# A change to a kernel

A Trainium2 kernel in raw Bass. Each change is traced through the code before it is run; then its result is given, and at the end why.

## The inputs

From the reference program:

~~~python
D_MODEL = 1024
BATCH = 1
SEQ = 256
DEPTH = 2
D_MIX = D_MODEL
HG_WIDTH = D_MIX // 2
HG_HEAD_DIM = 128
HG_HEADS = HG_WIDTH // HG_HEAD_DIM
HG_CHUNK = 64
NSA_WIDTH = D_MIX - HG_WIDTH
NSA_HEAD_DIM = 64
NSA_HEADS = NSA_WIDTH // NSA_HEAD_DIM
NSA_KV_GROUPS = 2
NSA_HPG = NSA_HEADS // NSA_KV_GROUPS
CMP_BLOCK = 32
CMP_STRIDE = 16
CMP_HIDDEN = 128
SLC_BLOCK = 64
SLC_TOPK = 16
SLC_LOCAL = 2
WINDOW = 512
Q_BLOCK = 64
N_BUCKETS = 32
MAX_DISTANCE = 128
D_FF = ((8 * D_MODEL // 3 + 255) // 256) * 256
ALPHA = (2.0 * DEPTH) ** 0.25
BETA = (8.0 * DEPTH) ** -0.25
KV_W = NSA_KV_GROUPS * NSA_HEAD_DIM
SPLIT_SIZES = (HG_WIDTH, HG_WIDTH, HG_WIDTH, HG_WIDTH, NSA_WIDTH, KV_W, KV_W, KV_W, KV_W, KV_W, KV_W, 3 * NSA_HEADS)
D_IN = sum(SPLIT_SIZES)
NEG = -1e30
BIG = 1e9
N_HEADS = 16
HEAD_DIM = 64
A_HEADS = 8
B_HEADS = 8
MOBA_BLOCK = 256
MOBA_TOPK = 3
MOBA_Q_CHUNK = 64
IDX_HEADS = 16
IDX_DIM = 64
DSA_TOPK_MAX = 256
DSA_Q_CHUNK = 128
REL_BUCKETS = 32
D_FF_2 = 2816
def setup_inputs(seed=0):
    out = dict(first_inputs(seed))
    for name, value in second_inputs(seed + 1).items():
        if name != "x":
            out[name + "_2"] = value
    return out
def setup_inputs(seed=0):
    import zlib
    import numpy as np
    out = dict(_drawn_inputs(seed))
    spreads = {}
    factors = {'hg_norm_w': 5.1,
     'cmp_pos_k': 33.812,
     'cmp_pos_v': 7.783,
     'rel_bias': 3.712,
     'idx_k_norm_2': 3.413,
     'ffn_norm_2': 2.725,
     'conv_b_2': 2.748,
     'final_norm_2': 8.002}
    for name, (base, spread) in spreads.items():
        noise = np.random.default_rng([zlib.crc32(name.encode()), seed]).standard_normal(out[name].shape)
        drawn = base * np.exp(spread * noise) if base else spread * noise
        out[name] = jnp.asarray(drawn.astype(out[name].dtype))
    for name, factor in factors.items():
        out[name] = (out[name] * factor).astype(out[name].dtype)
    return out
~~~

## The kernel

This version passes the check below. Parts that the changes do not touch are left out, as marked.

~~~python
from contextlib import ExitStack
import numpy as np
import concourse.bass as bass
from concourse import mybir
ALU = mybir.AluOpType
ACT = mybir.ActivationFunctionType
AX_X = mybir.AxisListType.X
F32 = mybir.dt.float32
F32R = mybir.dt.float32r
U8 = mybir.dt.uint8
P = 128
S = 256
NT = S // P
D = 1024
KT = D // P
DFF = 2816
FT = DFF // P
LAYERS = 4
PIECES = 2 * NT
TILE = 2048
SLOTS = 3
PARTS = 3
HSLOTS = 6
HEAD = 2
# ... lines 25 to 27 left out
HG_HEADS = 4
HEADS = 16
DH = 64
NC = 15
NCP = 16
CMP_KT = 16
NEG = -1e30
TAKEN = -2e30
# ... lines 36 to 41 stand in the diff
LBUFS = 3
HALVES = [0, 128, 64, 32, 16, 8, 4, 2, 1]
TRI = S + P
def projections(l):
    if l < 2:
        return ["hi0", "hi1", "hf0", "hf1", "hq0", "hq1", "kcvc", "nq0", "nq1", "w1k", "w1v", "kskw",
                "hg0", "hg1", "vsvw"]
# ... lines 49 to 53 left out
def ffn_order():
    order = []
    for r in range(FT // 2):
# ... lines 57 to 70 left out
def bank_order(closing=False):
    uses = [(0, "hi0"), (0, "hi1"), ("cmpbias",), ("biasrow",)]
    for l in range(LAYERS):
        def attention():
            out = []
            for s, t, _ in attention_steps():
                out += [(l, "S", s)] if s is not None else []
                out += [(l, "T", t)] if t is not None else []
            return out
        if l < 2:
            names = projections(l)
# ... lines 82 to 96 stand in the diff
        if l < LAYERS - 1:
            uses += behind_norm(4 if end == 3 else end, [(l + 1, name) for name in projections(l + 1)[:HEAD]],
                                closing)
    return uses
def index_heads(j):
    return range(3 * j, min(3 * j + 3, 16))
def behind_norm(n, heads, closing):
    first, second = [[(n, "xT", tt, q) for q in range(2)] for tt in range(NT)]
    return first + (second + heads if closing else heads + second)
def tail(l, kind):
    last = 3 if kind == "out" else FT // 2 - 1
    return [(l, f"{kind}{j}") for j in range(last - TAIL + 1, last + 1)]
# ... lines 109 to 111 left out
    return key[1] in ("w1k", "w1v")
POOL_AFTER = ["kcvc", "nq1", "kskw", "hg0"]
def turned(key):
    return key[1:2] in (("xT",), ("oT",), ("hoT",))
def build(nc, a):
    stream = stream_order()
    tile_no = {key: i for i, key in enumerate(stream)}
    full_no = {key: i for i, key in enumerate(bank_order(closing=True))}
    bank_no = {key: i for i, key in enumerate(bank_order())}
# ... lines 121 to 126 stand in the diff
    with ExitStack() as ctx:
        def sb(name, shape, dt=F32):
            return ctx.enter_context(nc.sbuf_tensor(name, shape, dt))
        def sem(name):
            return ctx.enter_context(nc.semaphore(name))
        bank = ctx.enter_context(nc.psum_tensor("bank", [P, 8, 512], F32))
        raw = sb("raw", [P, SLOTS, TILE])
        w_hi = sb("w_hi", [P, PARTS, TILE], F32R)
        w_lo = sb("w_lo", [P, PARTS, TILE], F32R)
        x = sb("x", [P, NT, D])
        res = sb("res", [P, NT, D])
        a_hi = sb("a_hi", [P, KT, S], F32R)
        a_lo = sb("a_lo", [P, KT, S], F32R)
        gains = sb("gains", [P, 2, D])
        bias_t = sb("bias_t", [P, 24, S])
        lbuf = sb("lbuf", [P, LBUFS, TRI])
        pT = sb("pT", [P, 2, TRI])
        ident = sb("ident", [P, P])
# ... lines 145 to 147 left out
        cmp_on = sb("cmp_on", [P, NT, NC])
# ... lines 149 to 152 left out
        gnorm = sb("gnorm", [P, 2, P])
# ... lines 154 to 157 left out
        conv_col = sb("conv_col", [P, 2, 2 * FT, 4])
# ... lines 159 to 197 left out
        o_hg = [dec[0][:, 0:512], dec[0][:, 512:1024]]
# ... lines 199 to 237 left out
        scratch = nc.dram_tensor("bias_rows", (24, REV), F32, kind="Internal").ap()
        tile_loaded = [sem(f"tile_loaded{i}") for i in range(SLOTS)]
# ... lines 240 to 251 left out
        bank_drained = [sem(f"bank_drained{i}") for i in range(RING)]
        consts_in = sem("consts_in")
# ... lines 254 to 259 stand in the diff
        act_step = sem("act_step")
        dve_step = sem("dve_step")
# ... lines 262 to 285 left out
        mix_done = sem("mix_done")
# ... lines 287 to 311 left out
        def wait_drained(eng, key):
            eng.wait_ge(bank_drained[bank_no[key] % RING], bank_no[key] // RING + 1)
        def drained(key):
            return bank_drained[bank_no[key] % RING], 1
# ... lines 316 to 322 left out
        def wait_used(eng, key):
            l, name = key
            kind = name.rstrip("0123456789")
            number = int(name[len(kind):] or 0)
            if kind in ("out", "down"):
                if number == {"out": 3, "down": FT // 2 - 1}[kind]:
                    eng.wait_ge(acc_full, (2 * l + (kind == "down") + 1) * PIECES)
                else:
                    eng.wait_ge(rows_used, l * (3 + FT // 2 - 1) + number + 1 + 3 * (kind == "down"))
            elif kind == "up":
                wait_full(eng, (l, "up" if number >= HEAD else "head", number))
# ... lines 334 to 349 left out
        def split_high(act, i):
            key = split_tiles[i]
            t = tile_no[key]
            act.wait_ge(tile_loaded[t % SLOTS], 16 * (t // SLOTS + 1))
            if i >= PARTS:
                wait_used(act, split_tiles[i - PARTS])
# ... lines 356 to 362 left out
        def take_rest(eng, i, done):
            t = tile_no[split_tiles[i]]
            for h in range(2):
                eng.wait_ge(w_hi_done, 2 * i + h + 1)
                eng.tensor_tensor(w_lo[:, i % PARTS, half_tile(h)], raw[:, t % SLOTS, half_tile(h)],
                                  w_hi[:, i % PARTS, half_tile(h)].bitcast(F32), ALU.subtract).then_inc(done, 1)
        def split_low(dve, i):
            if i not in on_pool:
                take_rest(dve, i, w_lo_done)
        def split_low_pool(pool, i):
            take_rest(pool, i, w_lo_pool)
        def split_behind(eng, key, split):
            i = split_no[key] + PARTS
            if i < len(split_tiles):
                split(eng, i)
        def turned_high(act, key, part):
            wait_full(act, key)
            act.activation(part, bank_of(key).rearrange("p (i t) -> p i t", i=4), ACT.Copy).then_inc(a_hi_done, 1)
        def turned_low(dve, key, part, high):
            dve.wait_ge(a_hi_done, turned_no[key] + 2)
            dve.tensor_tensor(part, bank_of(key).rearrange("p (i t) -> p i t", i=4), high.bitcast(F32),
                              ALU.subtract).then_inc(*drained(key))
# ... lines 385 to 404 left out
        LEVELS_AFTER = {"nq0": [0, 1], "nq1": [2], "hid": [3], "kskw": [4], "gt": [5], "hg0": [6], "hg1": [7],
# ... lines 406 to 415 left out
        def _(sp):
            def load(i):
                if i >= SLOTS:
                    old = stream[i - SLOTS]
                    if unsplit(old):
                        wait_used(sp, old)
                    else:
                        wait_split(sp, split_no[old])
                sp.dma_start(raw[:, i % SLOTS, :], a["stream"][i]).then_inc(tile_loaded[i % SLOTS], 16)
            sp.dma_start(xT0, a["xT"]).then_inc(x_in, 16)
            for i in range(SLOTS):
                load(i)
            for dst, name in ((one_hot_c, "one_hot_c"), (rel_c, "rel_c"), (one_hot[0:BUCKETS, :], "one_hot"),
                              (rel[0:BUCKETS, :], "rel"), (off_row[0:24, :], "off_row"),
                              (cmp_off[:, :, :], "cmp_off"), (mask_in, "hg_mask"), (lb[:, :, :], "lb"),
                              (w_gate_in, "w_gate")):
                sp.dma_start(dst, a[name]).then_inc(start_in, 16)
# ... lines 433 to 455 stand in the diff
                n = bank_no[key]
                if n >= RING:
                    pe.wait_ge(bank_drained[n % RING], n // RING)
                return bank_of(key)
            def close_bank(ins):
                ins.then_inc(bank_full, 1)
            def weights(key):
                i = split_no[key]
                wait_split(pe, i)
                return w_hi[:, i % PARTS, :], w_lo[:, i % PARTS, :]
# ... lines 466 to 470 left out
            def channel_tile(key, use=None):
                b = open_bank(use or key)
                w = [part.rearrange("p (k c) -> p k c", k=KT) for part in weights(key)]
                for c in range(2):
                    for k in range(KT):
                        mm = products(b[:, c * S:(c + 1) * S], [part[:, k, c * P:(c + 1) * P] for part in w],
                                      (a_hi[:, k, :], a_lo[:, k, :]), k == 0, k == KT - 1)
                close_bank(mm)
            def tokens(b, key, tt, norm=None):
                w = [part.rearrange("p (k c) -> p k c", k=KT) for part in weights(key)]
                t = slice(tt * P, (tt + 1) * P)
                for k in range(KT):
                    if norm is not None and k % 4 == 0:
                        wait_drained(pe, (norm, "xT", tt, k // 4))
                    mm = products(b[:, tt * S:(tt + 1) * S], (a_hi[:, k, t], a_lo[:, k, t]),
                                  [part[:, k, :] for part in w], k == 0, k == KT - 1)
                return mm
# ... lines 488 to 499 left out
            def few_channels(key, w, n):
                b = open_bank(key)
                for k in range(KT):
                    mm = products(b[0:n, 0:S], [part[:, k, :] for part in w], (a_hi[:, k, :], a_lo[:, k, :]),
                                  k == 0, k == KT - 1)
                close_bank(mm)
            def turn_few(key, rows, n):
                b = open_bank(key)
                for tt in range(NT):
                    mm = pe.transpose(b[:, tt * n:(tt + 1) * n], rows[:, tt * P:(tt + 1) * P], ident[0:n, 0:n])
# ... lines 510 to 512 left out
            def project(l, name):
                (token_tile if token_major(name) else channel_tile)((l, name))
            def x_transposes(n, tt):
                for q in range(2):
                    b = open_bank((n, "xT", tt, q))
                    pe.wait_ge(normed, normed_by(n, tt, q))
                    for i in range(4):
                        c = (4 * q + i) * P
                        mm = pe.transpose(b[:, i * P:(i + 1) * P], (x if n < 3 else res)[:, tt, c:c + P], ident[:, :])
                    close_bank(mm)
            def level(l, v):
                half = HALVES[v]
                if l * NLEV + v >= 2:
                    pe.wait_ge(picked, l * NLEV + v - 1)
                if v == 0:
                    if l == 1:
                        pe.wait_ge(acc_drained, 2 * PIECES)
                    pe.wait_ge(k_done, l + 1)
                    wait_drained(pe, (l, "hq1"))
                    lhs, rhs = k_t, q_t
                else:
                    pe.wait_ge(level_done, l * (NLEV - 1) + v)
                    lhs = rhs = lev[v % 2]
                out = level_banks(v)
                for h in range(HG_HEADS):
                    if half == P:
                        mm = pe.matmul(out[:, h * P:(h + 1) * P], lhs[:, h * S:h * S + P],
                                       rhs[:, h * S + P:(h + 1) * S], start=True, stop=True)
                        continue
                    for st in range(NT):
                        c = h * S + st * P
                        mm = pe.matmul(out[:, c:c + P], lhs[:, c:c + P], rhs[:, c:c + P], start=True, stop=True)
                mm.then_inc(product_done, 1)
            def attention(l):
                for s, t, v in attention_steps():
                    if s is not None:
                        half, h, q, k, _, _, _ = attn_io(l, s)
                        b = open_bank((l, "S", s))
                        pe.matmul(b[:, 0:S], q[:, P:S], k, start=True, stop=True)
                        close_bank(pe.matmul(b[:, S:TRI], q[:, 0:P], k[:, 0:P], start=True, stop=True))
                    if t is not None:
                        b = open_bank((l, "T", t))
                        e = lbuf[:, t % LBUFS, :]
                        pe.wait_ge(exp_done, l * HEADS + t + 1)
                        pe.transpose(b[:, 0:P], e[:, S:TRI], ident[:, :])
                        pe.transpose(b[:, P:2 * P], e[:, 0:P], ident[:, :])
                        close_bank(pe.transpose(b[:, 2 * P:3 * P], e[:, P:2 * P], ident[:, :]))
                    if v is not None:
                        half, h, _, _, val, _, _ = attn_io(l, v)
                        wait_drained(pe, (l, "T", v))
                        if v == 0:
                            if l < 2:
                                pe.wait_ge(picked, (l + 1) * NLEV)
                            else:
                                pe.wait_ge(acc_drained, 2 * l * PIECES)
                        pt = pT[:, v % 2, :]
                        o0 = bank[:, 4 + 2 * half, h * DH:(h + 1) * DH]
                        o1 = bank[:, 5 + 2 * half, h * DH:(h + 1) * DH]
                        pe.matmul(o0, pt[:, 0:P], val(0), start=True, stop=True)
                        pe.matmul(o1, pt[:, P:2 * P], val(0), start=True, stop=False)
                        pe.matmul(o1, pt[:, 2 * P:3 * P], val(1), start=False, stop=True).then_inc(pv_done, 1)
            def transposes_out(l, half, tt, src):
                b = open_bank((l, "oT", half, tt))
                for i in range(4):
                    mm = pe.transpose(b[:, i * P:(i + 1) * P], src[:, i * P:(i + 1) * P], ident[:, :])
                close_bank(mm)
            def add_rows(key, left, tt, first, last):
                w = [part.rearrange("p (k c) -> p k c", k=2) for part in weights(key)]
                for hf in range(2):
                    for kk in range(2):
                        mm = products(bank[:, 4 + 2 * tt + hf, :],
                                      [part[:, kk, tt * P:(tt + 1) * P] for part in left],
                                      [part[:, kk, hf * 512:(hf + 1) * 512] for part in w],
                                      first and kk == 0, last and kk == 1)
                    if last:
                        mm.then_inc(acc_full, 1)
                if tt == NT - 1 and not last:
                    mm.then_inc(rows_used, 1)
            def add_tail(l, kind, lefts, norm):
                keys = tail(l, kind)
                for tt in range(NT):
                    for i, (key, left) in enumerate(zip(keys, lefts)):
                        if tt == 1 and i == TAIL - 1 and norm not in (4, 8):
                            x_transposes(norm, 0)
                        if kind == "down" and tt == 0:
                            pe.wait_ge(h_done, l * FT + 2 * (FT // 2 - TAIL + i) + 2)
                        add_rows(key, left, tt, False, i == TAIL - 1)
# ... lines 600 to 614 stand in the diff
                for j in range(HEAD):
                    b = open_bank((l, "up", j))
                    wait_drained(pe, (l, "head", j))
                    for c in range(2):
                        for tt in range(NT):
                            src = tt * S + c * P
                            mm = pe.transpose(b[:, c * S + tt * P:c * S + (tt + 1) * P],
                                              head_rows[j][:, src:src + P], ident[:, :])
                    close_bank(mm)
            def feed_forward(l):
                for kind, j in ffn_order():
                    if kind == "up":
                        if j >= HEAD:
                            channel_tile((l, f"up{j}"), use=(l, "up", j))
                        if j == HEAD:
                            turn_heads(l)
                    elif j < FT // 2 - TAIL:
                        pe.wait_ge(h_done, l * FT + 2 * j + 2)
# ... lines 633 to 641 left out
            for l in range(LAYERS):
                if l == 0:
# ... lines 644 to 648 left out
                    for tt in range(NT):
                        for g in range(CG):
                            at = S - 1 + tt * P - 16 * CB * g - 31
                            c = (tt * CG + g) * CB * 8
                            mm = pe.matmul(b[:, c:c + CB * 8], one_hot_c[:, at:at + P], rel_c[:, :],
# ... lines 654 to 658 left out
                else:
                    heads = [(l, name) for name in projections(l)[:HEAD]]
                    behind_norm_tiles({1: 1, 2: 4, 3: 6}[l], heads, heads)
                if l < 2:
# ... lines 663 to 668 left out
                    pe.wait_ge(consts_in, CONSTS)
                    b = open_bank((l, "hid"))
                    wait_drained(pe, (l, "kcvc"))
                    for i, name in enumerate(("w1k", "w1v")):
                        t = tile_no[(l, name)]
                        pe.wait_ge(tile_loaded[t % SLOTS], 16 * (t // SLOTS + 1))
                        w = raw[:, t % SLOTS, :].rearrange("p (k c) -> p k c", k=CMP_KT)
                        for k in range(CMP_KT):
                            mm = pe.matmul(b[:, 32 * i:32 * i + 30], w[:, k, :],
# ... lines 678 to 694 left out
                    project(l, "hg0")
                    for v in LEVELS_AFTER["hg0"]:
                        level(l, v)
# ... lines 698 to 701 left out
                    for odd in range(2):
                        b = open_bank((l, "cs", odd))
                        lo = DH * odd
                        for tt in range(NT):
                            for j in range(4):
                                c = (tt * 4 + j) * NCP
# ... lines 708 to 717 stand in the diff
                        mm = pe.transpose(b[:, tt * P:(tt + 1) * P], cp[:, tt, :, :].rearrange("p h n -> p (h n)"),
                                          ident[:, :])
                    close_bank(mm)
                    for tt in range(NT):
                        b = open_bank((l, "ho", tt))
                        pe.wait_ge(picked, (l + 1) * NLEV)
                        wait_drained(pe, (l, "hi1"))
                        for h in range(HG_HEADS):
# ... lines 726 to 729 left out
                            mm = pe.matmul(o, s_hg[:, h * S + tt * P:h * S + (tt + 1) * P],
                                           v_hg[:, tt, h * P:(h + 1) * P], start=(tt == 0), stop=True)
                        close_bank(mm)
                    for tt in range(NT):
                        b = open_bank((l, "co", tt))
                        wait_drained(pe, (l, "cT"))
                        close_bank(pe.matmul(b[:, :], cpT[:, tt, :], vc8[:, :, :].rearrange("p h d -> p (h d)"),
                                             start=True, stop=True))
# ... lines 738 to 752 stand in the diff
                        few_channels((l, "kw"), w_idx, 80)
                        for j in range(4):
                            project(l, f"qi{j}")
# ... lines 756 to 758 left out
                        b = open_bank((l, "kiT"))
                        pe.wait_ge(ki_normed, NT)
                        for tt in range(NT):
                            mm = pe.transpose(b[:, tt * P:(tt + 1) * P], small[:, tt, :], ident[:, :])
                        close_bank(mm)
                    for j, name in enumerate(attention_tiles()):
                        project(l, name)
                        if l == 2:
                            for i in index_heads(j):
                                b = open_bank((l, "I", i))
# ... lines 769 to 773 left out
                                close_bank(pe.matmul(b[:, S:TRI], qi[lo:lo + DH, i // 2, 0:P],
                                                     kiT[lo:lo + DH, 0:P], start=True, stop=True))
# ... lines 776 to 785 stand in the diff
                feed_forward(l)
        @block.scalar
        def _(act):
            step = steps(act, act_step)
            def copy_out(key, dst, src=None, scale=1.0):
                wait_full(act, key)
                act.activation(dst, bank_of(key) if src is None else src, ACT.Copy,
# ... lines 793 to 805 left out
            def attention(l):
                for i in range(HEADS):
                    half, h = i // 8, i % 8
                    act.wait_ge(logit_done, l * HEADS + i + 1)
                    e = lbuf[:, i % LBUFS, :]
                    act.activation(e[:, 0:S], e[:, 0:S], ACT.Exp, scale=-1.0,
                                   bias=mxn[:, half, 1, h:h + 1], accum_out=esum[:, half, 1, h:h + 1])
                    act.activation(e[:, S:TRI], e[:, S:TRI], ACT.Exp, scale=-1.0,
                                   bias=mxn[:, half, 0, h:h + 1],
                                   accum_out=esum[:, half, 0, h:h + 1]).then_inc(exp_done, 1)
# ... lines 816 to 826 left out
            def around_norm(l, kind, norms):
                keys, turn = tail(l, kind), norms[-1]
                act.activation(nstat[:, 0, 18:19], eps_ln[:, 0:1], ACT.Sqrt)
                root(norms[0], 0)
                split_behind(act, keys[0], split_high)
                split_behind(act, keys[1], split_high)
                if len(norms) > 1:
                    root(turn, 0)
                elif turn != 8:
                    xT_out(turn, 0)
                split_behind(act, keys[2], split_high)
                if len(norms) > 1:
                    xT_out(turn, 0)
                for n in norms:
                    root(n, 1)
                if turn != 8:
                    xT_out(turn, 1)
# ... lines 844 to 852 left out
            def up(l, j):
# ... lines 854 to 856 left out
                if j >= 2:
                    act.wait_ge(h_done, l * FT + j - 1)
                if l < 2:
                    act.activation(gate_a[j % 2], b[:, 0:S], ACT.Silu).then_inc(act_gate, 1)
                else:
# ... lines 862 to 864 left out
                    act.activation(cgate[j % 2], b[:, S:2 * S], ACT.Identity, scale=conv_col[:, m, FT + j, 2:3],
                                   bias=conv_col[:, m, FT + j, 3:4]).then_inc(conv_in, 1)
                    act.wait_ge(conv_done, m * FT + j + 1)
                    act.activation(gate_a[j % 2], cgate[j % 2], ACT.Silu).then_inc(silu_done, 1)
            act.wait_ge(x_in, 16)
            act.activation(a_hi[:, :, :], xT0, ACT.Copy).then_inc(a_hi_done, 1)
# ... lines 871 to 873 left out
            for l in range(LAYERS):
                if l < 2:
# ... lines 876 to 913 left out
                    for g in range(2):
                        src = bank_of(key)[:, 32 + g * NC:32 + (g + 1) * NC]
# ... lines 916 to 943 left out
                    copy_out((l, "vsvw"), v_sw[:, :, :], two(bank_of((l, "vsvw"))))
                    split_behind(act, (l, "vsvw"), split_high)
                    act.activation(nstat[:, 0, 18:19], eps_ln[:, 0:1], ACT.Sqrt)
                    for tt in range(NT):
                        key = (l, "ho", tt)
                        wait_full(act, key)
                        for h in range(HG_HEADS):
# ... lines 951 to 953 left out
                    act.activation(stat[:, 8:16], stat[:, 0:8], ACT.Sqrt, scale=1.0 / P,
                                   bias=eps_rms[:, 0:1]).then_inc(hg_rstd, 1)
# ... lines 956 to 962 stand in the diff
                        copy_out((l, f"v{j}"), v2[:, :, j * S:(j + 1) * S], two(bank_of((l, f"v{j}"))))
                        split_behind(act, (l, f"v{j}"), split_high)
# ... lines 965 to 983 left out
                    for j, name in enumerate(attention_tiles()):
                        src = two(bank_of((l, name)))
                        if name[0] == "q":
                            copy_out((l, name), q2[:, 2 * j:2 * j + 2, :], src, scale=-(DH ** -0.5))
                        elif name[0] == "k":
                            copy_out((l, name), k2[:, 2 * j - 8:2 * j - 6, :], src)
                        else:
                            copy_out((l, name), v2[:, :, (j - 6) * S:(j - 5) * S], src)
                        split_behind(act, (l, name), split_high)
                        if l == 2:
                            for i in index_heads(j):
# ... lines 995 to 997 left out
                                    act.wait_ge(relu_used, i - 1)
# ... lines 999 to 1006 stand in the diff
                around_norm(l, "out", [mid])
                feed_forward(l)
                around_norm(l, "down", [3, 4] if end == 3 else [end])
        @block.vector
        def _(dve):
# ... lines 1012 to 1022 left out
            def pick(l, v):
# ... lines 1024 to 1026 left out
                src = level_banks(v)
                if HALVES[v] == P:
                    dve.tensor_copy(s_cross, src[:, 0:512]).then_inc(picked, 1)
                else:
                    dve.copy_predicated(s_hg.rearrange("p (n t) -> p n t", t=P), bc_mid(hg_mask[:, v, :], 8),
                                        src.rearrange("p (n t) -> p n t", t=P)).then_inc(picked, 1)
            def after(l, name):
                for v in LEVELS_AFTER.get(name, ()):
                    pick(l, v)
                for v in FACTORS_AFTER.get(name, ()):
                    level_product(l, v)
            def attention(l):
                for i, (s, t, _) in enumerate(attention_steps()):
                    if s is not None:
                        half, h, _, _, _, bh, indexed = attn_io(l, s)
                        key = (l, "S", s)
                        wait_full(dve, key)
                        if s >= LBUFS:
# ... lines 1045 to 1051 stand in the diff
                            dve.wait_ge(bias_sel, h + 1)
                            b1, b0 = bias_s[h % 2][:, 0:S], bias_s[h % 2][:, S:TRI]
                        else:
                            b1, b0 = bias_of(bh, 1), bias_of(bh, 0)
                        dve.tensor_tensor_reduce(o[:, 0:S], b[:, 0:S], b1, 1.0, 3e38, ALU.add, ALU.min,
                                                 mxn[:, half, 1, h:h + 1])
                        step(dve.tensor_tensor_reduce(o[:, S:TRI], b[:, S:TRI], b0, 1.0, 3e38, ALU.add, ALU.min,
                                                      mxn[:, half, 0, h:h + 1]))
                        dve.nop().then_inc(logit_done, 1)
                        dve.nop().then_inc(*drained(key))
                    if t is not None:
                        key = (l, "T", t)
                        wait_full(dve, key)
                        if t >= 2:
                            dve.wait_ge(pv_done, l * HEADS + t - 1)
                        dve.tensor_copy(pT[:, t % 2, :], bank_of(key)[:, 0:TRI]).then_inc(*drained(key))
                    if l == 2 and i < 4:
                        choose(1, range(2 * i, 2 * i + 2))
                    if l == 2 and i == 4:
                        dve.tensor_scalar(unsel, score, 1.5 * NEG, -NEG, ALU.is_gt, ALU.mult).then_inc(unsel_done, 1)
                    if i == 12:
                        weigh(l, 0)
                    if i in (13, 14):
                        mix(l, 0, i - 13)
# ... lines 1076 to 1081 stand in the diff
                    step(dve.max(stat[:, 8:16], part))
                    step(dve.match_replace(part, stat[:, 8:16], part, TAKEN))
# ... lines 1084 to 1089 left out
            def mix(l, half, tt):
# ... lines 1091 to 1093 left out
                if l < 2:
                    step(dve.tensor_tensor(res_tile(tt, 1), ps, w, ALU.mult))
                    step(dve.tensor_tensor(res[:, tt, 0:512], res[:, tt, 0:512], res[:, tt, 512:1024], ALU.add))
                    dve.nop().then_inc(mix_done, 1)
                else:
                    dve.tensor_tensor(res_tile(tt, half), ps, w, ALU.mult).then_inc(mix_done, 1)
            def res_tile(tt, half):
                return res[:, tt, half * 512:(half + 1) * 512].rearrange("p (h d) -> p h d", d=DH)
            def norm(n, tt):
                st = nstat[:, tt, :]
                for hf in range(2):
                    c = half_tile_rows(hf)
                    at = sum_of(n) * PIECES + piece(tt, hf)
                    rows = (res if n < 4 else x)[:, tt, c]
                    if n == 4:
                        dve.wait_ge(normed, normed_by(3, tt, hf))
# ... lines 1110 to 1115 stand in the diff
                            dve.scalar_tensor_tensor(rows, x[:, tt, c], ALPHA, acc, ALU.mult,
# ... lines 1117 to 1146 left out
            def xT_out(n, tt):
                for q in range(2):
                    part = (slice(None), slice(4 * q, 4 * q + 4), slice(tt * P, (tt + 1) * P))
                    turned_low(dve, (n, "xT", tt, q), a_lo[part], a_hi[part])
            def around_norm(l, kind, norms):
                keys, turn = tail(l, kind), norms[-1]
                for n in norms:
                    norm(n, 0)
                split_behind(dve, keys[1], split_low)
                if turn != 8:
                    xT_out(turn, 0)
                for n in norms:
                    norm(n, 1)
                if turn != 8:
                    xT_out(turn, 1)
# ... lines 1162 to 1169 left out
            def up(l, j):
# ... lines 1171 to 1173 left out
                if l < 2:
                    dve.wait_ge(act_gate, l * FT + j + 1)
                    dve.tensor_tensor(full, gate_a[j % 2], b[:, S:2 * S], ALU.mult).then_inc(*drained(key))
                    wait_drained(dve, key)
                else:
                    m = l - 2
                    dve.wait_ge(conv_in, m * FT + j + 1)
                    for tap in (1, 0):
                        lag = 2 - tap
                        for i, c in enumerate((cval[j % 2], cgate[j % 2])):
                            ins = dve.scalar_tensor_tensor(
# ... lines 1185 to 1189 left out
                    dve.wait_ge(conv_done, m * FT + j + 1)
                    dve.nop().then_inc(*drained(key))
                    dve.wait_ge(silu_done, m * FT + j + 1)
                    step(dve.tensor_tensor(full, gate_a[j % 2], cval[j % 2], ALU.mult))
                if j >= HSLOTS:
                    wait_used(dve, (l, f"down{(j - HSLOTS) // 2}"))
# ... lines 1196 to 1199 left out
            dve.tensor_tensor(a_lo[:, :, :], xT0, a_hi[:, :, :].bitcast(F32), ALU.subtract).then_inc(a_lo_done, 1)
# ... lines 1201 to 1205 left out
            def start():
# ... lines 1207 to 1212 left out
                for tt in range(NT):
                    src = bank_of(key)[:, tt * CG * CB * 8:tt * CG * CB * 8 + NC * 8].rearrange("p (n h) -> p h n", h=8)
                    ins = dve.tensor_tensor(cmp_bias[:, tt, :, :], src, bc_mid(cmp_off[:, tt, :], 8), ALU.add)
# ... lines 1216 to 1221 left out
            for l in range(LAYERS):
                if l < 2:
# ... lines 1224 to 1254 left out
                    if l == 0:
                        dve.wait_ge(consts_in, CONSTS)
# ... lines 1257 to 1262 left out
                    for i in range(2):
                        for g in range(2):
                            for par in range(2):
# ... lines 1266 to 1268 left out
                                src = bass.AP(base.tensor, base.offset,
                                              [list(base.ap[0]), [2, CMP_KT], [16, NC]])
                                lo = par * DH
                                ins = dve.tensor_tensor(blk[i][lo:lo + DH, :, g, :], src,
# ... lines 1273 to 1296 left out
                    for odd in range(2):
                        key = (l, "cs", odd)
                        wait_full(dve, key)
                        src = bank_of(key)[:, 0:P].rearrange("p (t j n) -> p t j n", t=NT, j=4)[:, :, :, 0:NC]
                        for tt in range(NT):
                            ins = dve.tensor_tensor(cl[:, tt, odd::2, :], src[:, tt, :, :],
# ... lines 1303 to 1312 left out
                    for tt in range(NT):
                        ins = dve.tensor_tensor(cmx[:, 2, 8 * tt:8 * tt + 8], cmx[:, 1, 8 * tt:8 * tt + 8],
                                                gates[:, tt, 0:8], ALU.mult)
                    step(ins)
                    step(dve.tensor_tensor(e3, e3, bc_last(cmx[:, 2, :], NC), ALU.mult))
                    for tt in range(NT):
# ... lines 1319 to 1327 stand in the diff
                                    bank_of(key)[:, 0:2 * P]).then_inc(*drained(key))
                    dve.wait_ge(hg_rstd, l + 1)
                    step(dve.reciprocal(stat[:, 8:16], stat[:, 8:16]))
                    dve.wait_ge(g_scaled, l + 1)
                    for tt in range(NT):
                        key = (l, "ho", tt)
                        for h in range(HG_HEADS):
                            c = slice(h * P, (h + 1) * P)
                            ins = dve.scalar_tensor_tensor(o_hg[tt][:, c], bank_of(key)[:, c],
# ... lines 1337 to 1339 left out
                    for tt in range(NT):
                        key = (l, "co", tt)
# ... lines 1342 to 1353 stand in the diff
                            split_behind(dve, (l, f"v{j}"), split_low)
                        split_behind(dve, (l, "qi0"), split_low)
# ... lines 1356 to 1361 left out
                        for j in range(1, 4):
                            split_behind(dve, (l, f"qi{j}"), split_low)
                        dve.wait_ge(score_in, 16)
                        for i in range(16):
                            if i % 3 == 0:
                                split_behind(dve, (l, attention_tiles()[i // 3]), split_low)
# ... lines 1368 to 1376 left out
                        for i, name in enumerate(attention_tiles()[6:]):
                            split_behind(dve, (l, name), split_low)
                            choose(0, range(2 * i, 2 * i + 2))
                    else:
# ... lines 1381 to 1390 stand in the diff
                if l == 1:
                    dve.wait_ge(w_idx_loaded, 16)
                    split_small(w_idx_in, [part[:, :, :] for part in w_idx], w_idx_split)
                feed_forward(l)
                around_norm(l, "down", [3, 4] if end == 3 else [end])
        @block.gpsimd
        def _(pool):
# ... lines 1398 to 1408 left out
            def next_gains(n, g, b=None):
                pool.wait_ge(normed, n * PIECES)
# ... lines 1411 to 1416 stand in the diff
            for l in range(2):
                pool.wait_ge(cumsum_done, l + 1)
                for v in range(1, NLEV):
# ... lines 1420 to 1423 left out
                    src = blocks(f_t, half)
                    mid = src[:, :, half - 1:half].to_broadcast([P, D // (2 * half), 2 * half])
                    pool.tensor_tensor(blocks(dec[v % 2], half), src, mid, ALU.subtract).then_inc(diff_done, 1)
                    if v >= 4 and v - 4 < len(POOL_AFTER) - 1:
                        split_behind(pool, (l, POOL_AFTER[v - 4]), split_low_pool)
                split_behind(pool, (l, POOL_AFTER[-1]), split_low_pool)
                for i in range(2):
                    wait_drained(pool, (l, f"hg{i}"))
                for tt in range(NT):
                    g3 = g_hg[:, tt, :].rearrange("p (h v) -> p h v", h=HG_HEADS)
                    ins = pool.tensor_tensor(g3, g3, bc_mid(gnorm[:, l, :], HG_HEADS), ALU.mult)
# ... lines 1435 to 1453 left out
            around_norm(2, "out")
# ... lines 1455 to 1458 left out
            for h in range(16):
                ins = pool.tensor_tensor(bias_t[:, 8 + h, :], bias_t[:, 8 + h, :],
                                         neglog, ALU.add)
            ins.then_inc(bias_log, 1)
            around_norm(2, "down")
            next_gains(7, a["rms_g"][3])
            around_norm(3, "out")
            next_gains(8, a["final_g"])
def bucket(dist):
    n = np.maximum(dist, 0)
    exact = BUCKETS // 2
    nf = np.maximum(n, 1).astype(np.float32)
    large = exact + (np.log(nf / np.float32(exact)) / np.float32(np.log(128 / exact))
                     * np.float32(BUCKETS - exact)).astype(np.int32)
    return np.where(n < exact, n, np.minimum(large, BUCKETS - 1))
def constants():
    f = np.float32
    p = np.arange(P)
    rev = np.arange(REV) - (P - 1)
# ... lines 1478 to 1482 left out
    off_row = np.broadcast_to(np.where(rev >= 0, 0.0, -NEG).astype(f), (24, REV)).copy()
    masks = np.zeros((P, len(HALVES), P), np.float32)
    for v, half in enumerate(HALVES):
# ... lines 1486 to 1520 left out
        for n, src in (("w1k", "cmp_w1_k"), ("w1v", "cmp_w1_v")):
# ... lines 1522 to 1583 left out
~~~

## The check

Each version is built for the chip and then run in the instruction-level simulator with its race detector on. The run must end, and the outputs must be finite and agree with the reference within bounds. A version can fail by a data race, a semaphore race, a deadlock, NaN or inf, wrong values, a read of memory that it has not written, or a refusal by the build. The simulator fills memory that was never written with NaN and refuses most reads of bytes that still belong to an earlier tile.

## Change 1, to the kernel above

~~~diff
--- before.py
+++ after.py
@@ -36,6 +36,7 @@
 TOPK = 64
 ARENA = 12288
 BUCKETS = 32
+BIAS_READS = 6
 REV = S + P - 1
 CB = 4
 CG = (NC + CB - 1) // CB
@@ -82,15 +83,15 @@
             uses += [(l, n) for n in names[HEAD:names.index("w1k")]]
             uses += [(l, n) for n in ("hid", "kskw", "gt", "kcv", "hg0", "gtT")] + [(l, "cs", 0), (l, "cs", 1)]
             uses += [(l, "hg1"), (l, "vsvw"), (l, "cT"), (l, "ho", 0), (l, "ho", 1), (l, "co", 0), (l, "co", 1)]
-            uses += attention() + [(l, "hoT", 0), (l, "hoT", 1), (l, "oT", 1, 0), (l, "oT", 1, 1)]
+            uses += attention() + [(l,) + key for tt in range(NT) for key in (("hoT", tt), ("oT", 1, tt))]
         elif l == 2:
             uses += [(l, n) for n in ("kw", "qi0", "kwT", "qi1", "qi2", "qi3", "kiT")]
             for j, name in enumerate(attention_tiles()):
                 uses += [(l, name)] + [(l, "I", i) for i in index_heads(j)]
-            uses += attention() + [(l, "oT", a, tt) for a in range(2) for tt in range(NT)]
+            uses += attention() + [(l, "oT", a, tt) for tt in range(NT) for a in range(2)]
         else:
             uses += [(l, n) for n in projections(l)[HEAD:]]
-            uses += attention() + [(l, "oT", a, tt) for a in range(2) for tt in range(NT)]
+            uses += attention() + [(l, "oT", a, tt) for tt in range(NT) for a in range(2)]
         mid, end = norm_after(l)
         uses += behind_norm(mid, [(l, "head", j) for j in range(HEAD)], closing)
         uses += [(l, "up", j) for j in [HEAD] + list(range(HEAD)) + list(range(HEAD + 1, FT))]
@@ -121,6 +122,7 @@
     split_tiles = [key for key in stream if not unsplit(key)]
     split_no = {key: i for i, key in enumerate(split_tiles)}
     on_pool = {split_no[tail(l, kind)[i]] + PARTS for l in range(LAYERS) for kind in ("out", "down") for i in (0, 2)}
+    on_pool |= {split_no[(l, f"up{FT - 2 + i}")] + PARTS for l in range(LAYERS) for i in range(2)}
     on_pool |= {split_no[(l, n)] + PARTS for l in range(2) for n in POOL_AFTER}
     turned_no = {key: i for i, key in enumerate(k for k in bank_order() if turned(k))}
     assert len(bank_no) == len(bank_order()) and len(tile_no) == len(stream)
@@ -254,6 +256,7 @@
         start_in = sem("start_in")
         x_in = sem("x_in")
         rows_out = sem("rows_out")
+        x_rows_in = sem("x_rows_in")
         bias_in = sem("bias_in")
         zeroed = sem("zeroed")
         lb_ready = sem("lb_ready")
@@ -433,23 +436,31 @@
             load(SLOTS)
             load(SLOTS + 1)
             for dst, name in ((pos[:, :, :, :], "pos"), (head_blocks[:, :], "head_blocks"), (w2[:, :, :], "w2"),
-                              (cmp_on[:, :, :], "cmp_on"), (ident[:, :], "ident"),
-                              (gnorm[:, :, :], "gnorm"), (x[:, :, :], "x"), (conv_col[:, :, :, :], "conv_col"),
+                              (cmp_on[:, :, :], "cmp_on"), (ident[:, :], "ident"), (gnorm[:, :, :], "gnorm"),
                               (idx_norm[:, :], "idx_norm")):
                 sp.dma_start(dst, a[name]).then_inc(consts_in, 16)
+            load(SLOTS + 2)
             sp.wait_ge(bias_row_ready, 1)
             sp.dma_start(scratch, bias_row[0:24, :]).then_inc(rows_out, 16)
-            load(SLOTS + 2)
+            load(SLOTS + 3)
             sp.wait_ge(rows_out, 16)
-            sp.dma_start(bias_t[:, :, :], bass.AP(scratch.tensor, 0, [[1, P], [REV, 24], [1, S]])).then_inc(bias_in, 16)
-            for i in range(SLOTS + 3, len(stream)):
+            load(SLOTS + 4)
+            for g in range(BIAS_READS):
+                heads = slice(g * 24 // BIAS_READS, (g + 1) * 24 // BIAS_READS)
+                src = bass.AP(scratch.tensor, heads.start * REV, [[1, P], [REV, 24 // BIAS_READS], [1, S]])
+                sp.dma_start(bias_t[:, heads, :], src).then_inc(bias_in, 16)
+                load(SLOTS + 5 + g)
+            sp.dma_start(x[:, :, :], a["x"]).then_inc(x_rows_in, 16)
+            load(SLOTS + 5 + BIAS_READS)
+            sp.dma_start(conv_col[:, :, :, :], a["conv_col"]).then_inc(x_rows_in, 16)
+            for i in range(SLOTS + 6 + BIAS_READS, len(stream)):
                 load(i)
             for tt in range(NT):
                 sp.wait_ge(normed, 8 * PIECES + piece(tt, 1))
                 sp.dma_start(a["out"][:, tt, :], res[:, tt, :]).then_inc(out_sem, 16)
             sp.wait_ge(out_sem, 16 * NT)
         STARTS = 9 * 16
-        CONSTS = 9 * 16
+        CONSTS = 7 * 16
         @block.tensor
         def _(pe):
             def open_bank(key):
@@ -600,15 +611,21 @@
                 if norm == 4:
                     x_transposes(norm, 0)
             def output_projection(l):
-                for half in range(2):
-                    for tt in range(NT):
-                        if (l, "oT", half, tt) in bank_no:
-                            wait_drained(pe, (l, "oT", half, tt))
-                        else:
-                            wait_drained(pe, (l, "hoT", tt))
-                pe.wait_ge(mix_done, (2 * l + 2) * NT)
                 left = [[part[:, 2 * r:2 * r + 2, :] for part in (a_hi, a_lo)] for r in range(4)]
                 for tt in range(NT):
+                    for half in range(2):
+                        if l < 2 and half == 0:
+                            b = open_bank((l, "hoT", tt))
+                            wait_drained(pe, (l, "ho", tt))
+                            for i in range(HG_HEADS):
+                                mm = pe.transpose(b[:, i * P:(i + 1) * P], o_hg[tt][:, i * P:(i + 1) * P], ident[:, :])
+                            close_bank(mm)
+                        else:
+                            pe.wait_ge(mix_done, (2 * l + half) * NT + tt + 1)
+                            transposes_out(l, half, tt, res[:, tt, 0:512] if l < 2
+                                           else res[:, tt, half * 512:(half + 1) * 512])
+                    for half in range(2):
+                        wait_drained(pe, (l, "hoT", tt) if l < 2 and half == 0 else (l, "oT", half, tt))
                     add_rows((l, "out0"), left[0], tt, True, False)
                 add_tail(l, "out", left[1:], norm_after(l)[0])
             def turn_heads(l):
@@ -708,10 +725,14 @@
                                 mm = pe.matmul(b[:, c:c + NC], nq[lo:lo + DH, j, tt * P:(tt + 1) * P],
                                                kc2[lo:lo + DH, j // 2, :], start=True, stop=True)
                         close_bank(mm)
-                    for name in ("hg1", "vsvw"):
-                        project(l, name)
-                        for v in LEVELS_AFTER[name]:
-                            level(l, v)
+                    project(l, "hg1")
+                    for v in LEVELS_AFTER["hg1"]:
+                        level(l, v)
+                    b = open_bank((l, "vsvw"))
+                    tokens(b, (l, "vsvw"), 0)
+                    for v in LEVELS_AFTER["vsvw"]:
+                        level(l, v)
+                    close_bank(tokens(b, (l, "vsvw"), 1))
                     b = open_bank((l, "cT"))
                     pe.wait_ge(cmp_prob, l + 1)
                     for tt in range(NT):
@@ -738,15 +759,6 @@
                     wait_drained(pe, (l, "vsvw"))
                     wait_drained(pe, (l, "kskw"))
                     attention(l)
-                    for tt in range(NT):
-                        b = open_bank((l, "hoT", tt))
-                        wait_drained(pe, (l, "ho", tt))
-                        for i in range(HG_HEADS):
-                            mm = pe.transpose(b[:, i * P:(i + 1) * P], o_hg[tt][:, i * P:(i + 1) * P], ident[:, :])
-                        close_bank(mm)
-                    for tt in range(NT):
-                        pe.wait_ge(mix_done, 2 * l * NT + NT + tt + 1)
-                        transposes_out(l, 1, tt, res[:, tt, 0:512])
                 else:
                     if l == 2:
                         pe.wait_ge(w_idx_split, 1)
@@ -776,10 +788,6 @@
                     for name in ["v0", "v1"] + attention_tiles():
                         wait_drained(pe, (l, name))
                     attention(l)
-                    for half in range(2):
-                        for tt in range(NT):
-                            pe.wait_ge(mix_done, (2 * l + half) * NT + tt + 1)
-                            transposes_out(l, half, tt, res[:, tt, half * 512:(half + 1) * 512])
                 output_projection(l)
                 behind_norm_tiles(norm_after(l)[0], [(l, f"up{j}") for j in range(HEAD)],
                                   [(l, "head", j) for j in range(HEAD)])
@@ -956,7 +964,6 @@
                     attention(l)
                     for tt in range(NT):
                         turned_high(act, (l, "hoT", tt), a_hi[:, 0:4, tt * P:(tt + 1) * P])
-                    for tt in range(NT):
                         turned_high(act, (l, "oT", 1, tt), a_hi[:, 4:8, tt * P:(tt + 1) * P])
                 else:
                     for j in range(HEAD):
@@ -999,8 +1006,8 @@
                                 act.activation(relu[i % 2], bank_of(key)[:, 0:TRI], ACT.Relu,
                                                scale=DH ** -0.5).then_inc(*drained(key))
                     attention(l)
-                    for half in range(2):
-                        for tt in range(NT):
+                    for tt in range(NT):
+                        for half in range(2):
                             turned_high(act, (l, "oT", half, tt), a_hi[:, 4 * half:4 * half + 4, tt * P:(tt + 1) * P])
                 split_behind(act, (l, "out0"), split_high)
                 mid, end = norm_after(l)
@@ -1045,7 +1052,7 @@
                             wait_full(dve, (l, "T", s - LBUFS))
                         b, o = bank_of(key), lbuf[:, s % LBUFS, :]
                         if l == 0 and s == 0:
-                            dve.wait_ge(bias_in, 16)
+                            dve.wait_ge(bias_in, 16 * BIAS_READS)
                         if l == 3 and s == 0:
                             dve.wait_ge(bias_log, 1)
                         if indexed:
@@ -1076,6 +1083,10 @@
                 weigh(l, 1)
                 for tt in range(NT):
                     mix(l, 1, tt)
+                    for half in range(2):
+                        part = (slice(None), slice(4 * half, 4 * half + 4), slice(tt * P, (tt + 1) * P))
+                        turned_low(dve, (l, "hoT", tt) if l < 2 and half == 0 else (l, "oT", half, tt),
+                                   a_lo[part], a_hi[part])
             def choose(n, times):
                 part = (score[:, 0:S], score[:, S:TRI])[n]
                 for i in times:
@@ -1110,6 +1121,8 @@
                     else:
                         dve.wait_ge(acc_full, at)
                         acc = bank[:, 4 + 2 * tt + hf, :]
+                        if n == 0:
+                            dve.wait_ge(x_rows_in, 2 * 16)
                         if 0 < n < 4:
                             dve.wait_ge(normed, normed_by(n - 1, tt, hf))
                         if n < 4:
@@ -1319,9 +1332,10 @@
                         ins = dve.tensor_tensor(cp[:, tt, :, 0:NC], ce[:, tt, :, :], bc_mid(cmp_on[:, tt, :], 8),
                                                 ALU.mult)
                     ins.then_inc(cmp_prob, 1)
-                    for name in ("hg1", "vsvw"):
-                        split_behind(dve, (l, name), split_low)
-                        after(l, name)
+                    split_behind(dve, (l, "hg1"), split_low)
+                    after(l, "hg1")
+                    after(l, "vsvw")
+                    split_behind(dve, (l, "vsvw"), split_low)
                     key = (l, "cT")
                     wait_full(dve, key)
                     dve.tensor_copy(cpT[:, :, :].rearrange("p t c -> p (t c)"),
@@ -1342,12 +1356,6 @@
                         wait_full(dve, key)
                         dve.tensor_copy(res[:, tt, 0:512], bank_of(key)).then_inc(*drained(key))
                     attention(l)
-                    for tt in range(NT):
-                        part = (slice(None), slice(0, 4), slice(tt * P, (tt + 1) * P))
-                        turned_low(dve, (l, "hoT", tt), a_lo[part], a_hi[part])
-                    for tt in range(NT):
-                        part = (slice(None), slice(4, 8), slice(tt * P, (tt + 1) * P))
-                        turned_low(dve, (l, "oT", 1, tt), a_lo[part], a_hi[part])
                 else:
                     if l == 2:
                         for j in range(HEAD):
@@ -1381,10 +1389,6 @@
                         for name in projections(l):
                             split_behind(dve, (l, name), split_low)
                     attention(l)
-                    for half in range(2):
-                        for tt in range(NT):
-                            part = (slice(None), slice(4 * half, 4 * half + 4), slice(tt * P, (tt + 1) * P))
-                            turned_low(dve, (l, "oT", half, tt), a_lo[part], a_hi[part])
                 split_behind(dve, (l, "out0"), split_low)
                 mid, end = norm_after(l)
                 around_norm(l, "out", [mid])
@@ -1411,6 +1415,9 @@
                 load_gains(g, b)
             def around_norm(l, kind):
                 keys = tail(l, kind)
+                if kind == "down":
+                    for i in range(2):
+                        split_behind(pool, (l, f"up{FT - 2 + i}"), split_low_pool)
                 split_behind(pool, keys[0], split_low_pool)
                 split_behind(pool, keys[2], split_low_pool)
             load_gains(a["ln1_g"][0], a["ln1_b"][0])
~~~

### Trace

1. The hunks in order.
- `BIAS_READS = 6` is added.
- `bank_order` interleaves `hoT`/`oT` per `tt` at the end of attention, for all layers.
- `on_pool` gains the split tiles `PARTS` behind `up20` and `up21` of every layer (FT = 22).
- Semaphore `x_rows_in` is added.
- On SP, `x` and `conv_col` leave the constants, `bias_t` loads in six pieces, stream loads move between them, and `CONSTS` becomes 7*16.
- PE `output_projection` takes in the `hoT`/`oT` transposes per `tt`. The separate loops in both branches go.
- PE splits `vsvw` into two token halves around its levels.
- ACT reorders `turned_high`, twice.
- DVE waits `bias_in` for 16*6, runs `turned_low` inside `attention` after each `mix(l, 1, tt)`, waits `x_rows_in` for 32 at n == 0, moves the `vsvw` split behind its pick, and drops three `turned_low` loops.
- Pool `around_norm` does two more splits for "down".

2. Constants. The remaining list is pos, head_blocks, w2, cmp_on, ident, gnorm and idx_norm: seven DMAs, 7*16 = 112, which equals `CONSTS`. `x` and `conv_col` raise `x_rows_in` to 32, and only the full value is waited for, so neither DMA can stand in for the other. The first printed read of `x` rows is `x[:, tt, c]` in `norm`, after `dve.wait_ge(x_rows_in, 2 * 16)`. `conv_col` is read in `up` only for l >= 2, long after `normed` has passed through that wait. This closes.

3. Bias pieces. With 24/6 = 4 heads each, g = 0 covers 0:4, g = 2 covers 8:12 and g = 5 covers 20:24. The source offsets are 0, 8*REV and 20*REV, and each AP is [1,P],[REV,4],[1,S], matching `bias_t[:, heads, :]`. All six follow `sp.wait_ge(rows_out, 16)`. The DVE wait of 96 is the full sum. Load indices run SLOTS+2, +3, +4, then +5 to +10, then +5+6 = +11, and the loop starts at SLOTS+12. No tile is skipped or doubled. Could an early load block the bias on SP? Loads up to SLOTS+10 wait for layer 0 splits, and layer 0 has 15 projection tiles before attention, so none of these tiles lies behind the first bias read.

4. Bank order. PE for l < 2 opens hoT0, oT(1,0), hoT1, oT(1,1). The list comprehension yields the same, ACT's merged loop does too, and DVE takes half 0 then half 1 for each tt. For l >= 2 all four agree on (0,0), (1,0), (0,1), (1,1). `turned_no` derives from the same list, so `turned_no[key] + 2` matches ACT's increments.

5. The removed wait `mix_done >= (2l+2)*NT`: does `add_rows` now overwrite PV banks too soon? PV half 0 sits in banks 4 and 5, half 1 in 6 and 7. `add_rows` for tt = 0 writes 4 and 5, which `mix(l, 0, 0)` and `mix(l, 0, 1)` read. PE first waits `(2l+1)*NT + 1`, for l = 0 the value 3, past both half 0 mixes. For tt = 1 it writes 6 and 7 after waiting for 4, past both half 1 mixes. Every bank is drained first.

6. Could DVE and PE now block each other there? DVE runs mix(1,0), then `turned_low` for tt 0. PE needs value 3, which that mix supplies, then transposes, and ACT writes `a_hi`. DVE drains, PE runs `add_rows` for tt 0, and tt 1 repeats. `add_rows` reads token columns 0:128 while ACT writes 128:256, which are disjoint. The weights of `out0` are split behind `hg0` for l < 2, before attention. No cycle appears.

7. `vsvw`. The tt = 1 matmuls start the bank's second half with a start flag. The Trainium skill's PSUM page says such a flag clears written bits over the bank and not data, so the finished tt = 0 half stays. DVE picks after `vsvw` before splitting, and the split needs ACT, which waits for the bank to close after `tokens(..., 1)`. The intervening level needs earlier picks and `level_done`. The producers are partly left out, but `after(l, "hg1")` comes earlier on DVE, so the reorder follows PE's new order.

8. Pool splits. Which tiles are newly on Pool, and who splits them? `split_low` does its work only under `if i not in on_pool`, so DVE drops every member of the set. The set is built by `for l in range(LAYERS) for i in range(2)`, so it includes l = 3. The down tail is TAIL tiles; `tail(l, kind)` with keys[0], [1], [2] gives down8, down9, down10 of layer 3. PE uses them in `add_tail` at the end of `feed_forward`, hence after up20 and up21. The body of `ffn_order` is left out, but at least three down tiles come behind up21 in use order, so `split_no[up20] + 3` and `split_no[up21] + 3` are real tiles of layer 3; if the tail directly follows up21, they are down9 and down10.

9. Pool performs these splits only in `around_norm` under `if kind == "down"`. The printed end of the Pool block is `around_norm(2, "down")`, `next_gains(7, ...)`, `around_norm(3, "out")`, `next_gains(8, a["final_g"])`, and then `def bucket`. There is no `around_norm(3, "down")`. Before the change none was needed: down8+3 and down10+3 of the last layer lie beyond the end of `split_tiles`, where `split_behind` does nothing. The new members lie inside it.

10. Consequence. For layer 3, ACT still writes `w_hi` of the two tiles. DVE skips their `w_lo`, and Pool has ended its stream. PE in `weights(key)` calls `wait_split(pe, i)`. Its body is left out, but the low half of a Pool tile is signalled only by `take_rest(pool, i, w_lo_pool)`, so a correct count asks for increments nobody makes. PE stalls there, `acc_full` never reaches its last values, DVE's final norm waits, and SP waits on `normed`.

11. Layers 0 to 2. Pool takes up20+3, up21+3, tail 0 + 3, tail 2 + 3 in rising order. The calls for layers 0 and 1 are in left-out lines; layer 2's is printed.

12. Weighing: the split of steps 8 to 10 is missing on every schedule. The other hunks closed in what is printed. The expected first failure is a hang in the last layer's feed-forward tail, with PE waiting for a low half that no engine writes. If `wait_split` did not cover Pool tiles, stale `w_lo` data would be used instead, which is much less likely.

Verdict before the run: it deadlocks (chance of passing: 4 in 100).

### Result

The version deadlocked.

~~~text
DeadlockException: Deadlock detected!
simulate(): machine quiescent with 38 timeline(s) still parked — deadlock:
  core 0 I-10883: parked on SemWait { wait: SyncWait { sync_type: semaphore, id: 106, ant_name: Some("w_lo_pool"), wait_mode: sem_ge_imm, wait_value: Some(58), wait_reg: None }, receive_overhead_ns: 29 }
  core 0 I-12783: parked on SemWait { wait: SyncWait { sync_type: semaphore, id: 156, ant_name: Some("sum_done"), wait_mode: sem_ge_imm, wait_value: Some(17), wait_reg: None }, receive_overhead_ns: 8 }
  core 0 I-15977: parked on SemWait { wait: SyncWait { sync_type: semaphore, id: 154, ant_name: Some("acc_full"), wait_mode: sem_ge_imm, wait_value: Some(29), wait_reg: None }, receive_overhead_ns: 7 }
~~~

## Trying a fix

Steps 8 to 10 found this fault. The parked wait on `w_lo_pool` asks for 58, two past the 56 made by Pool's 28 tiles: 8 from `POOL_AFTER`, 18 in layers 0 to 2, 2 behind layer 3's "out". A repair must supply Pool's missing `around_norm(3, "down")`.

~~~diff
--- before.py
+++ after.py
@@ -1472,4 +1472,5 @@
             around_norm(3, "out")
             next_gains(8, a["final_g"])
+            around_norm(3, "down")
 def bucket(dist):
     n = np.maximum(dist, 0)
~~~

The added call makes both missing low splits, so `w_lo_pool` ends at 60. Its two tail calls should find indices past the end of `split_tiles` and do nothing. `next_gains(8, ...)` waits only for norms up to 7, which precede this feed-forward, so no cycle arises. The slots are guarded through `w_hi_done`. The remaining risk is a fault late in layer 3, or a race or wrong value, that the deadlock hid; that seems small. Chance of passing: 92 in 100.

The patched version passed the check.

The run confirms that the added call ends the deadlock, with nothing hidden behind it in the simulator; the patched version was not run on a chip. The patch cures the fault and gives up no part of the change. The 18 Pool tiles in layers 0 to 2 and the empty tail calls rest partly on left-out lines. Limiting the added `on_pool` line to `range(LAYERS - 1)` would likely serve too, handing two splits back to DVE, so the "must" before the patch was too strong: the added call is one repair and not the only one. DVE's calls behind the `up` tiles stand in left-out lines.

## Why change 1 failed

The rule comes from the code: `split_low` skips every member of `on_pool`, so each member inside `split_tiles` needs a `split_behind` call on Pool. Before the change, layer 3's two down entries lay past the end, so the missing Pool call cost nothing. A chip would hang too, since no instruction makes the missing increments (not run).

The trace in hindsight. Steps 8 to 10 decided it, and they hold. The constants of step 2 (7*16 = 112), the 96 and the loop start `SLOTS + 12` of step 3, and the `mix_done` values 3 and 4 of step 5 hold on a recount.

Step 10 rested on the unprinted body of `wait_split`; the parked wait on `w_lo_pool` settles that it covers Pool tiles, and excludes the stale-data alternative. Step 3's "wait for layer 0 splits" rested on the unprinted stream order and is inexact: for the unsplit `w1k` and `w1v`, most likely among these tiles, `load` waits by `wait_used`, though that use also precedes attention. Unprinted lines likewise carried step 5 (in `mix`), step 8 (`ffn_order`) and step 11 (Pool calls for layers 0 and 1). The patched version passes with the other hunks in place, so the simulator finds no fault in them together.

To carry over. When a change adds members to a set that moves work from one engine to another, match every member that stands for real work, the last loop trip included, with a call on the receiving engine; a call that earlier did nothing for the last layer may now be needed.
